# Placing the second run's attention and expert-choice steps in the software-pipelined schedule: a tapered offset in place of a constant one

A Trainium2 kernel in raw Bass, reviewed for correctness before it was run.

## The reference

~~~python
import math
import jax, jax.numpy as jnp
from jax import lax
import numpy as np
D_MODEL = 1024
BATCH = 1
SEQ = 256
DEPTH = 2
CHUNK = 64
Q_BLOCK = 128
SPARSE_Q_BLOCK = 64
TOKEN_BLOCK = 128
D_MIX = D_MODEL
DIFF_WIDTH = D_MIX // 2
DSA_WIDTH = D_MIX - DIFF_WIDTH
DIFF_HEAD_DIM = 64
DIFF_V_DIM = 2 * DIFF_HEAD_DIM
DIFF_HEADS = DIFF_WIDTH // DIFF_V_DIM
DSA_HEAD_DIM = 64
DSA_HEADS = DSA_WIDTH // DSA_HEAD_DIM
IDX_HEADS = 4
IDX_DIM = 64
IDX_TOPK_MAX = 256
DIFF_QK_COLS = DIFF_HEADS * 2 * DIFF_HEAD_DIM
DIFF_V_COLS = DIFF_HEADS * DIFF_V_DIM
DSA_COLS = DSA_HEADS * DSA_HEAD_DIM
IDX_Q_COLS = IDX_HEADS * IDX_DIM
IN_WIDTHS = (DIFF_QK_COLS, DIFF_QK_COLS, DIFF_V_COLS, DSA_COLS, DSA_COLS, DSA_COLS, IDX_Q_COLS, IDX_DIM, IDX_HEADS)
V_SEGMENTS = (2, 5)
IN_COLS = sum(IN_WIDTHS)
PEER_HEADS = 8
PEER_N_KEYS = 128
PEER_N_EXPERTS = PEER_N_KEYS * PEER_N_KEYS
PEER_QUERY_DIM = 256
PEER_HALF_DIM = PEER_QUERY_DIM // 2
PEER_TOPK = 16
PLE_DIM = 256
LN_EPS = 1e-5
DEEPNORM_ALPHA = (2 * DEPTH) ** 0.25
DEEPNORM_BETA = (8 * DEPTH) ** -0.25
NEG_INF = -1e30
kernel_name = "hybrid_diffattn_dsa_peer_deepnorm"
def layer_norm(x, g, b):
    xf = x.astype(jnp.float32)
    mu = jnp.mean(xf, axis=-1, keepdims=True)
    xc = xf - mu
    var = jnp.mean(xc * xc, axis=-1, keepdims=True)
    y = xc * lax.rsqrt(var + LN_EPS) * g.astype(jnp.float32) + b.astype(jnp.float32)
    return y.astype(x.dtype)
def rms_norm(x, g):
    xf = x.astype(jnp.float32)
    y = xf * lax.rsqrt(jnp.mean(xf * xf, axis=-1, keepdims=True) + LN_EPS)
    return y * g.astype(jnp.float32)
def alibi_slopes(n):
    return 2.0 ** (-8.0 * jnp.arange(1, n + 1, dtype=jnp.float32) / n)
def chunk_end(t):
    return (t // CHUNK + 1) * CHUNK
def diff_attention(q, k, v, lam, slopes):
    B, S, H = q.shape[:3]
    nb = S // Q_BLOCK
    scale = DIFF_HEAD_DIM ** -0.5
    kf = k.astype(jnp.float32)
    vf = v.astype(jnp.float32)
    key_pos = jnp.arange(S)
    q_blocks = jnp.moveaxis(q.reshape(B, nb, Q_BLOCK, H, 2, DIFF_HEAD_DIM), 1, 0)
    def block(args):
        qb, bi = args
        t = bi * Q_BLOCK + jnp.arange(Q_BLOCK)
        visible = key_pos[None, :] < chunk_end(t)[:, None]
        bias = -slopes[:, None, None] * jnp.abs(t[:, None] - key_pos[None, :]).astype(jnp.float32)
        s = jnp.einsum('bqhmd,bkhmd->bmhqk', qb.astype(jnp.float32), kf) * scale + bias
        s = jnp.where(visible, s, NEG_INF)
        a = jax.nn.softmax(s, axis=-1)
        w = a[:, 0] - lam * a[:, 1]
        return jnp.einsum('bhqk,bkhe->bqhe', w, vf)
    out = lax.map(block, (q_blocks, jnp.arange(nb)))
    return jnp.moveaxis(out, 0, 1).reshape(B, S, H, DIFF_V_DIM)
def indexed_sparse_attention(q, k, v, qi, ki, wi, slopes, topk):
    B, S, H, d = q.shape
    nb = S // SPARSE_Q_BLOCK
    scale = DSA_HEAD_DIM ** -0.5
    kf = k.astype(jnp.float32)
    vf = v.astype(jnp.float32)
    kif = ki.astype(jnp.float32)
    key_pos = jnp.arange(S)
    def to_blocks(a):
        return jnp.moveaxis(a.reshape((B, nb, SPARSE_Q_BLOCK) + a.shape[2:]), 1, 0)
    def block(args):
        qb, qib, wib, bi = args
        t = bi * SPARSE_Q_BLOCK + jnp.arange(SPARSE_Q_BLOCK)
        end = chunk_end(t)
        visible = key_pos[None, :] < end[:, None]
        dots = jax.nn.relu(jnp.einsum('bqjd,bsd->bqjs', qib.astype(jnp.float32), kif))
        iscore = jnp.einsum('bqj,bqjs->bqs', wib.astype(jnp.float32), dots)
        iscore = jnp.where(visible[None], iscore, NEG_INF)
        _, sel = lax.top_k(iscore, topk)
        valid = sel < end[None, :, None]
        kg = jax.vmap(lambda kk, ii: kk[ii])(kf, sel)
        vg = jax.vmap(lambda vv, ii: vv[ii])(vf, sel)
        s = jnp.einsum('bqhd,bqkhd->bhqk', qb.astype(jnp.float32), kg) * scale
        dist = jnp.abs(t[None, :, None] - sel).astype(jnp.float32)
        s = s - slopes[None, :, None, None] * dist[:, None]
        s = jnp.where(valid[:, None], s, NEG_INF)
        a = jax.nn.softmax(s, axis=-1)
        return jnp.einsum('bhqk,bqkhd->bqhd', a, vg)
    out = lax.map(block, (to_blocks(q), to_blocks(qi), to_blocks(wi), jnp.arange(nb)))
    return jnp.moveaxis(out, 0, 1).reshape(B, S, H, d)
def token_mixers(h, w_in, w_out, lam_vecs, subln_g, lam_init):
    B, S, _ = h.shape
    proj = h @ w_in
    split_points = np.cumsum(IN_WIDTHS)[:-1].tolist()
    dq, dk, dv, sq, sk, sv, iq, ik, iw = jnp.split(proj, split_points, axis=-1)
    lv = lam_vecs.astype(jnp.float32)
    lam = jnp.exp(jnp.sum(lv[0] * lv[1])) - jnp.exp(jnp.sum(lv[2] * lv[3])) + lam_init
    dq = dq.reshape(B, S, DIFF_HEADS, 2, DIFF_HEAD_DIM)
    dk = dk.reshape(B, S, DIFF_HEADS, 2, DIFF_HEAD_DIM)
    dv = dv.reshape(B, S, DIFF_HEADS, DIFF_V_DIM)
    a_out = diff_attention(dq, dk, dv, lam, alibi_slopes(DIFF_HEADS))
    a_out = rms_norm(a_out, subln_g) * (1.0 - lam_init)
    topk = min(IDX_TOPK_MAX, S // 4)
    sq = sq.reshape(B, S, DSA_HEADS, DSA_HEAD_DIM)
    sk = sk.reshape(B, S, DSA_HEADS, DSA_HEAD_DIM)
    sv = sv.reshape(B, S, DSA_HEADS, DSA_HEAD_DIM)
    iq = iq.reshape(B, S, IDX_HEADS, IDX_DIM) * (IDX_DIM ** -0.5)
    iw = iw * (IDX_HEADS ** -0.5)
    b_out = indexed_sparse_attention(sq, sk, sv, iq, ik, iw, alibi_slopes(DSA_HEADS), topk)
    mixed = jnp.concatenate([a_out.reshape(B, S, DIFF_WIDTH), b_out.reshape(B, S, DSA_WIDTH)], axis=-1)
    return mixed.astype(h.dtype) @ w_out
def peer_ffn(h, w_q, sub_keys, u_tab, v_tab):
    B, S, D = h.shape
    nb = (B * S) // TOKEN_BLOCK
    xb = h.reshape(nb, TOKEN_BLOCK, D)
    skf = sub_keys.astype(jnp.float32)
    def block(xt):
        q = (xt @ w_q).reshape(TOKEN_BLOCK, PEER_HEADS, 2, PEER_HALF_DIM).astype(jnp.float32)
        s = jnp.einsum('thcd,hckd->thck', q, skf)
        s1, i1 = lax.top_k(s[:, :, 0], PEER_TOPK)
        s2, i2 = lax.top_k(s[:, :, 1], PEER_TOPK)
        cand = (s1[..., :, None] + s2[..., None, :]).reshape(TOKEN_BLOCK, PEER_HEADS, PEER_TOPK * PEER_TOPK)
        cidx = (i1[..., :, None] * PEER_N_KEYS + i2[..., None, :]).reshape(TOKEN_BLOCK, PEER_HEADS, PEER_TOPK * PEER_TOPK)
        best, pos = lax.top_k(cand, PEER_TOPK)
        eidx = jnp.take_along_axis(cidx, pos, axis=-1)
        g = jax.nn.softmax(best, axis=-1)
        u = u_tab[eidx]
        act = jax.nn.gelu(jnp.einsum('thkd,td->thk', u, xt).astype(jnp.float32), approximate=False)
        vv = v_tab[eidx]
        return jnp.einsum('thk,thkd->td', (g * act).astype(xt.dtype), vv)
    out = lax.map(block, xb)
    return out.reshape(B, S, D)
def setup_inputs(seed: int = 0) -> dict:
    key = jax.random.key(seed)
    ks = jax.random.split(key, 20)
    f32 = jnp.float32
    x = jax.random.normal(ks[0], (BATCH, SEQ, D_MODEL), f32)
    p = jax.random.normal(ks[1], (DEPTH, BATCH, SEQ, PLE_DIM), f32)
    ln_in_g = 1.0 + 0.02 * jax.random.normal(ks[2], (D_MODEL,), f32)
    ln_in_b = 0.02 * jax.random.normal(ks[3], (D_MODEL,), f32)
    col_scale = jnp.concatenate([
        jnp.full((w,), DEEPNORM_BETA if i in V_SEGMENTS else 1.0, f32) for i, w in enumerate(IN_WIDTHS)])
    w_in = jax.random.normal(ks[4], (DEPTH, D_MODEL, IN_COLS), f32) * (D_MODEL ** -0.5) * col_scale
    w_out = jax.random.normal(ks[5], (DEPTH, D_MIX, D_MODEL), f32) * (D_MIX ** -0.5) * DEEPNORM_BETA
    diff_lambda = 0.1 * jax.random.normal(ks[6], (DEPTH, 4, DIFF_HEAD_DIM), f32)
    diff_subln_g = 1.0 + 0.02 * jax.random.normal(ks[7], (DEPTH, DIFF_V_DIM), f32)
    ln1_g = 1.0 + 0.02 * jax.random.normal(ks[8], (DEPTH, D_MODEL), f32)
    ln1_b = 0.02 * jax.random.normal(ks[9], (DEPTH, D_MODEL), f32)
    peer_wq = jax.random.normal(ks[10], (DEPTH, D_MODEL, PEER_HEADS * PEER_QUERY_DIM), f32) * (D_MODEL ** -0.5)
    peer_subkeys = jax.random.normal(ks[11], (DEPTH, PEER_HEADS, 2, PEER_N_KEYS, PEER_HALF_DIM), f32) * (PEER_HALF_DIM ** -0.5)
    peer_u = jax.random.normal(ks[12], (DEPTH, PEER_N_EXPERTS, D_MODEL), f32) * (D_MODEL ** -0.5)
    peer_v = jax.random.normal(ks[13], (DEPTH, PEER_N_EXPERTS, D_MODEL), f32) * (PEER_HEADS ** -0.5) * DEEPNORM_BETA
    ple_wg = jax.random.normal(ks[14], (DEPTH, D_MODEL, D_MODEL), f32) * (D_MODEL ** -0.5)
    ple_bg = 0.02 * jax.random.normal(ks[15], (DEPTH, D_MODEL), f32)
    ple_wp = jax.random.normal(ks[16], (DEPTH, PLE_DIM, D_MODEL), f32) * (PLE_DIM ** -0.5) * DEEPNORM_BETA
    ln2_g = 1.0 + 0.02 * jax.random.normal(ks[17], (DEPTH, D_MODEL), f32)
    ln2_b = 0.02 * jax.random.normal(ks[18], (DEPTH, D_MODEL), f32)
    return {"x": x, "p": p, "ln_in_g": ln_in_g, "ln_in_b": ln_in_b, "w_in": w_in, "w_out": w_out,
            "diff_lambda": diff_lambda, "diff_subln_g": diff_subln_g, "ln1_g": ln1_g, "ln1_b": ln1_b,
            "peer_wq": peer_wq, "peer_subkeys": peer_subkeys, "peer_u": peer_u, "peer_v": peer_v,
            "ple_wg": ple_wg, "ple_bg": ple_bg, "ple_wp": ple_wp, "ln2_g": ln2_g, "ln2_b": ln2_b}
def reference(x, p, ln_in_g, ln_in_b, w_in, w_out, diff_lambda, diff_subln_g, ln1_g, ln1_b,
              peer_wq, peer_subkeys, peer_u, peer_v, ple_wg, ple_bg, ple_wp, ln2_g, ln2_b):
    h = layer_norm(x, ln_in_g, ln_in_b)
    for i in range(DEPTH):
        lam_init = 0.8 - 0.6 * math.exp(-0.3 * i)
        mix = token_mixers(h, w_in[i], w_out[i], diff_lambda[i], diff_subln_g[i], lam_init)
        h = layer_norm(DEEPNORM_ALPHA * h + mix, ln1_g[i], ln1_b[i])
        r = DEEPNORM_ALPHA * h + peer_ffn(h, peer_wq[i], peer_subkeys[i], peer_u[i], peer_v[i])
        gate = jax.nn.sigmoid((r @ ple_wg[i] + ple_bg[i]).astype(jnp.float32)).astype(r.dtype)
        r = r + gate * (p[i] @ ple_wp[i])
        h = layer_norm(r, ln2_g[i], ln2_b[i])
    return h
_drawn_inputs = setup_inputs
def setup_inputs(seed=0):
    import zlib
    import numpy as np
    out = dict(_drawn_inputs(seed))
    spreads = {}
    factors = {'diff_subln_g': 5.968, 'ple_bg': 25.965}
    for name, (base, spread) in spreads.items():
        noise = np.random.default_rng([zlib.crc32(name.encode()), seed]).standard_normal(out[name].shape)
        drawn = base * np.exp(spread * noise) if base else spread * noise
        out[name] = __import__('jax').numpy.asarray(drawn.astype(out[name].dtype))
    for name, factor in factors.items():
        out[name] = (out[name] * factor).astype(out[name].dtype)
    return out
~~~

## The kernel before

This version failed with a data race:

~~~text
RaceCondition: Single-core race (core 0)
WRITE(ex) without proper synchronization with prior op WRITE(ex) which is Activation instruction #431, but this WRITE is only synchronized with Activation instructions through #415.
Prior Instruction I-3210 : ACT Activation out=[dt.float32@ex_set+1536:[[2048, 128], [1, 128]], dt.float32@den_set+6:[[8, 128], [1, 1]]] in=[dt.float32@sc_set+1536:[[2048, 128], [1, 128]], dt.float32@nmx_set+6:[[8, 128], [1, 1]], 0.125, 0] func=ActivationFunctionType.Exp  update:S[dexp_ready]++1
Current Instruction I-6149 : DVE TensorTensor out=[dt.float32@ex_set+1536:[[2048, 128], [1, 512]]] in=[dt.float32@posf_set+32:[[64, 128], [1, 32], [0, 16]], dt.float32@fixed_set+800:[[1280, 128], [0, 32], [1, 16]]] op=AluOpType.is_equal  update:S[dve_link]++1
~~~

Parts that the change does not touch are left out, as marked.

~~~python
from contextlib import ExitStack
import numpy as np
import concourse.bass as bass
from concourse import mybir
F32 = mybir.dt.float32
U32 = mybir.dt.uint32
ALU = mybir.AluOpType
ACT = mybir.ActivationFunctionType
AX = mybir.AxisListType
D = 1024
T = 128
SEQ = 256
TILES = SEQ // T
DEPTH = 2
KC = D // 128
CHUNK = 64
DH = 64
DIFF_HEADS, DSA_HEADS, IDX_HEADS = 4, 8, 4
DV = 128
TOPK = 64
PH = 8
NKEYS = 128
PK = 16
HALVES = 2 * PH
SLOTS = PH * PK
NEXP = NKEYS * NKEYS
PLE = 256
EPS = 1e-5
ALPHA = (2 * DEPTH) ** 0.25
SCALE = DH ** -0.5
FAR = 3.0e33
UNSEEN = 3.0e35
TAKEN = -3.0e38
LAM_INIT = [0.8 - 0.6 * float(np.exp(-0.3 * i)) for i in range(DEPTH)]
OWIN = 3396
RUNS = DEPTH * TILES
def slopes(n):
    return [2.0 ** (-8.0 * (i + 1) / n) for i in range(n)]
WRING = 8
U_SQ, U_IQ, U_IK, U_V, U_WO, U_WQ = 8, 16, 18, 19, 27, 35
U_SK = U_WQ + HALVES
MIX_UNITS = U_SK + 2
CLOSE_UNITS = 8 + 2
BANKS = 6
BLOCKS = 4
BT = T // BLOCKS
QUADS = SLOTS // 4
PAIRS = 2 * QUADS
RING = 8
GROUPS = [(0, 1), (1, 1), (2, 2), (4, 2), (6, 2)]
GS = 2 * PK
P_IN, P_LN1, P_LN2, P_BG, P_PAR, PROWS = 0, 2, 6, 10, 12, 16
S_PAR, S_G, S_B, S_BG = range(4)
# ... lines 54 to 59 left out
MIX = [Run("mix", n) for n in range(RUNS)]
CLOSE = [Run("close", n) for n in range(RUNS)]
def score_banks(run, part):
    name, i = part[:2], int(part[2])
    return [f"{name}{2 * i}", f"{name}{2 * i + 1}"] if i <= run.tile else []
def banks_of(run, part):
    if part[:2] in ("ds", "ss"):
# ... lines 67 to 69 left out
    if part in ("spt0", "spt1"):
        per = run.tile + 1
        return [f"spt{per * int(part[3]) + i}" for i in range(per)]
    if part[:2] in ("pq", "ps") or part[:4] == "perm":
        return [] if part[-1] == "b" else [part.rstrip("a")]
    if part[:2] == "hx":
        return [f"hx{part[2]}l", f"hx{part[2]}r"]
# ... lines 77 to 80 left out
            "rT": ["rT0", "rT1"], "g0a": ["gate0"], "g1a": ["gate1"], "ple": ["ple0", "ple1"]}.get(part, [])
def units_of(part):
    pairs = {"dq": 0, "dk": 4, "sq": U_SQ, "sk": U_SQ + 4, "dv": U_V, "sv": U_V + 4}
    if part[:2] in pairs and part[2:] in ("0", "1"):
        u = pairs[part[:2]] + 2 * int(part[2])
        return [u, u + 1]
    if part[:3] == "mix":
        u = U_WO + 4 * int(part[3]) + 2 * "ab".index(part[4])
        return [u, u + 1]
    if part[:2] == "pq":
        u = U_WQ + 2 * (GROUPS[int(part[2])][0] + "ab".index(part[3]))
        return [u, u + 1]
    if part in ("g0a", "g0b", "g1a", "g1b"):
        u = 4 * int(part[1]) + 2 * "ab".index(part[2])
        return [u, u + 1]
    return {"idx": [U_IQ, U_IQ + 1, U_IK], "ple": [8, 9], "ps0": [U_SK], "ps3": [U_SK + 1]}.get(part, [])
def loads_of(part, run):
    return [] if run is CLOSE[3] else units_of(part)
PROJECT_PLAN = [
    ("rows", None, 8, None), ("T", 10, 11, None), ("par", 10, 11, None), ("idx", 11, 12, None),
    ("dq0", 12, None, None), ("dq1", 12, 13, None), ("dk0", 13, None, None), ("dk1", 13, 14, None),
    ("sq0", 14, None, None), ("sq1", 14, 15, None),
]
ATTEND_PLAN = [
    ("ds0", 15, None, 17), ("ds1", 15, None, 18), ("ix", 16, 17, 19), ("sk0", 16, None, None), ("sk1", 17, 18, None),
    ("exps0", None, 18, None), ("exps1", None, 19, None), ("dv0", 17, None, None), ("dv1", 18, 19, None),
    ("sv0", 19, None, None), ("sv1", 19, 20, None),
    ("sel0", None, None, 20), ("wts0", None, None, 21), ("wts1", None, None, 22), ("sel1", None, None, 22),
    ("sel2", None, None, 23), ("sel3", None, None, 24), ("far", None, None, 24),
    ("dpt", 23, 24, None), ("ss0", 23, None, 25), ("ss1", 24, None, 26), ("dpv", 25, 26, None),
    ("sexp0", None, 26, None), ("sexp1", None, 27, None), ("rms", None, 28, 27), ("rms2", None, None, 29),
    ("spt0", 27, 28, None), ("spt1", 28, 29, None), ("spv", 30, None, None), ("merge", None, None, 32),
    ("mT0", 30, 31, None), ("gb0", 30, 31, None), ("gb1", 31, 32, None), ("mix0a", 32, None, None), ("mix1a", 32, None, None),
    ("mT1", 33, 34, None), ("mix0b", 34, None, None), ("mix1b", 35, None, None),
    ("n1a", None, 38, 37), ("n1b", None, None, 39), ("h1T", 40, 41, None),
    ("pq0a", 41, 42, None), ("ps0", 42, 43, None), ("pq1a", 43, 44, None), ("ps1", 44, 45, None),
    ("A0a", None, None, 44), ("B0a", None, None, 45), ("pq2a", 45, None, None), ("C0a", None, 47, 46), ("pq2b", 46, 47, None),
    ("A1a", None, None, 47), ("ps2", 47, 48, None), ("C0b", None, None, 48), ("pq3a", 48, None, None),
    ("B1a", None, None, 49), ("perm0", 49, None, 51), ("pq3b", 49, 50, None), ("C1a", None, 51, 50), ("ps3", 50, 51, None),
    ("C1b", None, None, 52), ("pq4a", 52, None, None), ("perm1", 53, None, 55), ("pq4b", 53, 54, None),
    ("A2a", None, None, 53), ("A2b", None, None, 54), ("ps4", 54, 55, None), ("B2a", None, None, 56), ("B2b", None, None, 57),
    ("C2a", None, 59, 58), ("C2b", None, None, 60), ("perm2", 61, None, 63), ("A3a", None, None, 61), ("A3b", None, None, 62),
    ("B3a", None, None, 64), ("B3b", None, None, 65), ("C3a", None, 67, 66), ("C3b", None, None, 68), ("perm3", 69, None, 71),
    ("A4a", None, None, 72), ("A4b", None, None, 73), ("B4a", None, None, 74), ("B4b", None, None, 75),
    ("C4a", None, 77, 76), ("C4b", None, None, 78), ("perm4", 79, None, 81),
]
TURN_PLAN = [
    ("hx0", 61, None, None), ("hx1", 62, None, None), ("hx2", 63, None, None),
    ("hx3", 64, None, None), ("hx", None, 64, None), ("init", 64, None, None),
]
CLOSE_PLAN = [
    ("crows", None, 0, None), ("rT", 0, 1, None), ("ple", 1, 2, None), ("g0a", 1, None, None), ("g0b", 2, 3, None),
    ("g1a", 3, None, None), ("g1b", 3, 4, None), ("gb0", 4, 5, None), ("gb1", 5, 6, None),
    ("blend0", None, None, 5), ("blend1", None, None, 6), ("n2a", None, 8, 7), ("n2b", None, None, 9),
]
LAST_PLE = [("ple", 1, 2, None)]
LAST_CLOSE = [
    ("taking", None, 0, None), ("rT", 0, 0, None), ("g0a", 0, None, None), ("g0b", 0, 0, None), ("g1a", 0, None, None), ("g1b", 0, 0, None),
    ("blend0", None, None, 0), ("blend1", None, None, 0), ("n2a", None, 0, 0), ("n2b", None, None, 0),
]
START_PE = ("T par idx dq0 dq1 dk0 dk1 ds0 ix sq0 sq1 sk0 sk1 dv0 dv1 ss0 dpt sv0 dpv sv1 mT0 mix0a mix1a spt0 spt1 spv mT1 "
            "mix0b mix1b h1T pq0a ps0 hx0 hx1 hx2 hx3 init pq1a ps1 perm0").split()
START_ACT = ("embed0 rows T par idx dq1 dk1 ix exps0 exps1 sq1 sk1 dv1 dpt dpv sexp0 sexp1 sv1 rms mT0 spt0 spt1 mT1 embed1 n1a "
             "h1T pq0a ps0 hx C0a pq1a ps1").split()
START_DVE = ("embed0 ds0 ix sel0 wts0 wts1 sel1 sel2 sel3 far ss0 rms rms2 merge embed1 n1a n1b A0a B0a C0a C0b perm0").split()
FIRST_PLAN = [
    ("pq2a", 0, None, None), ("pq2b", 1, 2, None), ("ps2", 2, 3, None), ("pq3a", 3, None, None), ("pq3b", 4, 5, None),
    ("ps3", 5, 6, None), ("pq4a", 6, None, None), ("pq4b", 7, 8, None), ("ps4", 8, 9, None),
    ("A1a", None, None, 0), ("B1a", None, None, 1), ("C1a", None, 2, 1), ("C1b", None, None, 2), ("perm1", 3, None, 4),
    ("A2a", None, None, 3), ("A2b", None, None, 4), ("B2a", None, None, 5), ("B2b", None, None, 6), ("C2a", None, 8, 7),
    ("C2b", None, None, 8), ("perm2", 9, None, 11), ("A3a", None, None, 11), ("A3b", None, None, 12), ("B3a", None, None, 13),
    ("B3b", None, None, 14), ("C3a", None, 16, 15), ("C3b", None, None, 16), ("perm3", 17, None, 19), ("A4a", None, None, 17),
    ("A4b", None, None, 18), ("B4a", None, None, 19), ("B4b", None, None, 20), ("C4a", None, 22, 21), ("C4b", None, None, 22),
    ("perm4", 23, None, 25),
]
PROJECT_FIRST, ATTEND_FIRST = -3, 6
def make_plan():
    plan = {e: [[] for _ in range(RUNS + 2)] for e in ("PE", "ACT", "DVE")}
    plan["PE"][0] = [(0, p, MIX[0]) for p in START_PE]
    plan["ACT"][0] = [(0, p, MIX[0]) for p in START_ACT]
    plan["DVE"][0] = [(0, p, MIX[0]) for p in START_DVE]
    def lay(phase, rows, run, shift=0):
        for part, *pairs in rows:
            for e, p in zip(("PE", "ACT", "DVE"), pairs):
                if p is not None:
                    p += shift
                    plan[e][phase + p // PAIRS].append((p % PAIRS, part, run))
    lay(1, FIRST_PLAN, MIX[0])
    for k in range(1, RUNS + 1):
        if k < RUNS:
            lay(k, TURN_PLAN, MIX[k])
        if k > 1:
            lay(k, CLOSE_PLAN, CLOSE[k - 2])
        if k == RUNS:
            lay(k, LAST_PLE, CLOSE[3])
        if k < RUNS:
            lay(k, PROJECT_PLAN, MIX[k], PROJECT_FIRST if k == 1 else 0)
            lay(k, ATTEND_PLAN, MIX[k], ATTEND_FIRST if k == 1 else 0)
    lay(RUNS + 1, LAST_CLOSE, CLOSE[3])
    for e in plan:
        for phase in range(1, RUNS + 1):
            plan[e][phase].sort(key=lambda x: x[0])
    return plan
PLAN = make_plan()
def pe_order():
    for phase in range(RUNS + 2):
        for p, part, run in PLAN["PE"][phase]:
            yield part, run
def count_uses():
    bank, unit, b, u = {}, {}, 0, 0
    for part, run in pe_order():
        for name in banks_of(run, part):
            bank[run.key, name] = (b % BANKS, b // BANKS)
            b += 1
        for k in loads_of(part, run):
            unit[run.key, k] = (u % WRING, u // WRING)
            u += 1
    for k in range(CLOSE_UNITS):
        unit[CLOSE[3].key, k] = unit[CLOSE[2].key, k]
    return bank, unit
BANK, UNIT = count_uses()
class Count:
    def __init__(self, sem):
        self.sem, self.n = sem, 0
    def one(self):
        self.n += 1
        return 1
def build(nc, t):
    x_d, out_d, uv_d, wmix_d, wclose_d, prm_d, pT_d, fixed_d = (
        t[k] for k in ("x", "out", "uv", "wmix", "wclose", "prm", "pT", "fixed"))
    ctx = ExitStack()
    with ctx:
        def sb(name, shape, dt=F32):
            return ctx.enter_context(nc.sbuf_tensor(name, shape, dt))
        def sem(name):
            return ctx.enter_context(nc.semaphore(name))
        rows = sb("rows", [128, RING, 2 * D])
        wring = sb("wring", [128, WRING, D])
        hx = sb("hx", [128, BLOCKS, D])
        dqT, dkT = sb("dqT", [128, 4, T]), sb("dkT", [128, 4, SEQ])
        sqT, skT = sb("sqT", [128, 4, T]), sb("skT", [128, 4, SEQ])
        iqT, ikT = sb("iqT", [128, 2, T]), sb("ikT", [128, SEQ])
        val = sb("val", [128, TILES, D])
        iw = sb("iw", [128, IDX_HEADS])
        h, res, mixed = (sb(n, [128, D]) for n in ("h", "res", "mixed"))
        xT, qT = sb("xT", [128, KC, T]), sb("qT", [128, KC, T])
        sc = sb("sc", [128, 8, SEQ])
        ex = sb("ex", [128, 8, SEQ])
        probsT = sb("probsT", [128, 16, T])
        prm = sb("prm", [PROWS, D])
        selrow = sb("selrow", [PROWS, 4, 128])
        dpar = sb("dpar", [128, 4 * DH + DV])
        pT = sb("pT", [128, RUNS, 2, T])
        fixed = sb("fixed", [128, FCOLS])
        dg, idg = sb("dg", [128, RING, BT]), sb("idg", [128, 2, 4, BT])
        far, iscore = sb("far", [128, SEQ]), sb("iscore", [128, SEQ])
        m8 = sb("m8", [128, 8])
        mx, nmx, den, rden = (sb(n, [128, 8]) for n in ("mx", "nmx", "den", "rden"))
        sden, snmx, smx, srd = (sb(n, [128, 8]) for n in ("sden", "snmx", "smx", "srd"))
        lamw, ssq = sb("lamw", [128, 8]), sb("ssq", [128, 8])
        stats, mv, rstd = sb("stats", [128, 2, 6]), sb("mv", [128, 2]), sb("rstd", [128, 3])
        v16 = sb("v16", [128, HALVES, PK])
        i16, i16f = sb("i16", [128, HALVES, PK], U32), sb("i16f", [128, HALVES, PK])
        best = sb("best", [128, 2, PK])
        pos, posb = sb("pos", [128, 2, PK], U32), sb("posb", [128, 2, GS], U32)
        posf, sel = sb("posf", [128, 2, GS]), sb("sel", [128, 2, GS])
        gexp, gsum = sb("gexp", [128, GS]), sb("gsum", [128, 2, 2])
        chosen = sb("chosen", [128, 2, GS])
        rows_of = sb("rows_of", [128, 2, SLOTS], U32)
        g_of = sb("g_of", [128, 2, SLOTS])
        dots, gel = sb("dots", [128, RING]), sb("gel", [128, RING])
        acc = ctx.enter_context(nc.psum_tensor("acc", [128, D], F32))
        banks = [ctx.enter_context(nc.psum_tensor(f"bank{i}", [128, 512], F32)) for i in range(BANKS)]
# ... lines 254 to 286 left out
        def walk(engine, part_of, pair_of):
            for phase in range(RUNS + 2):
                todo = PLAN[engine][phase]
                if not 1 <= phase <= RUNS:
                    for _, part, run in todo:
                        part_of(part, run)
                    continue
                for p in range(PAIRS):
                    for at, part, run in todo:
                        if at == p:
                            part_of(part, run)
                    pair_of(phase - 1, p // 2, p % 2)
        def full_at(run, name):
            b, before = BANK[run.key, name]
# ... lines 301 to 313 left out
        for part, run in pe_order():
            for k in loads_of(part, run):
                name = (closes if run.stage == "mix" else closes_c).get(k)
                if name is None:
                    n_used += 1
                    unit_done[UNIT[run.key, k]] = (unit_used, n_used)
                else:
                    unit_done[UNIT[run.key, k]] = full_at(run, name)
        @block.sync
        def _(sp):
            sp.dma_start(res[:], x_d[0]).then_inc(x0_landed, 16)
            sp.dma_start(fixed[:, 0:128], fixed_d[:, 0:128]).then_inc(ident_landed, 16)
            def unit(run, k):
                slot, before = UNIT[run.key, k]
                if before > 0:
                    sp.wait_ge(*unit_done[slot, before - 1])
                table = wmix_d if run.stage == "mix" else wclose_d
                sp.dma_start(wring[:, slot, :], table[run.layer, k]).then_inc(unit_landed[slot], 16)
            for part, run in pe_order():
                for k in loads_of(part, run):
                    unit(run, k)
                if part == "idx" and run is MIX[0]:
                    sp.dma_start(fixed[:, 128:FCOLS], fixed_d[:, 128:FCOLS]).then_inc(fixed_landed, 16)
                if part == "sk0" and run is MIX[0]:
                    sp.dma_start(hx[:, 1, :], x_d[1]).then_inc(x1_landed, 16)
                    sp.dma_start(rows[:, 7, :], prm_d[P_LN1:P_LN1 + 2, :].rearrange("a d -> (a d)")[None, :].broadcast_to([128, 2 * D])
                                 ).then_inc(ln1_landed, 16)
                    sp.dma_start(pT[:].rearrange("p n a k -> p n (a k)"), pT_d.rearrange("n p k -> p n k")).then_inc(pT_landed, 16)
# ... lines 342 to 349 left out
        def _(pool):
            for phase in range(RUNS):
                for q in range(QUADS):
                    for g, (h0, nh) in enumerate(GROUPS):
                        if q == 4 * h0:
                            pool.wait_ge(rows_picked, len(GROUPS) * phase + g + 1)
                    for c in range(BLOCKS):
                        k = 4 * (QUADS * phase + q) + c
                        slot = k % RING
                        if k >= RING and c % 2 == 0:
                            pool.wait_ge(pair_done, (k - RING) // 2 + 1)
                        pool.indirect_dma_start(
                            out=rows[:, slot, :], out_offset=None, in_=uv_d[phase // TILES],
                            in_offset=bass.IndirectOffsetOnAxis(ap=rows_of[:, phase % 2, 4 * q + c:4 * q + c + 1], axis=0),
                        ).then_inc(row_landed[slot], 16)
        @block.scalar
        def _(act):
            A = nc.scalar.activation
# ... lines 368 to 392 left out
            def part_of(part, run):
                n, tile = run.n, run.tile
                cols = slice(tile * T, tile * T + T)
                if part in ("embed0", "embed1", "n1a", "n2a"):
                    root()
                if part == "rows":
                    if n == 0:
                        act.wait_ge(ident_landed, 16)
# ... lines 401 to 437 left out
                if part in ("exps0", "exps1"):
                    half = int(part[4])
                    act.wait_ge(dmax_ready, n + n // 2 + 1 + half * tile)
                    for i in range(4 * half, 4 * half + 4):
# ... lines 442 to 449 left out
                if part in ("sexp0", "sexp1"):
                    half = int(part[4])
                    act.wait_ge(smax_ready, n + n // 2 + 1 + half * tile)
                    for i in range(4 * half, 4 * half + 4):
                        A(ex[:, i, 0:run.keys], sc[:, i, 0:run.keys], ACT.Exp, bias=snmx[:, i:i + 1], scale=SCALE,
                          accum_out=sden[:, i:i + 1]).then_inc(sexp_ready, 1)
                if part in ("spt0", "spt1"):
                    for name in banks_of(run, part):
                        take(run, name, quarter(probsT, int(name[3])))
                if part == "rms":
                    act.wait_ge(ms_ready, n + 1)
                    A(ssq[:, 4:8], ssq[:, 0:4], ACT.Sqrt).then_inc(rms_ready, 1)
                if part in ("gb0", "gb1"):
                    for name in banks_of(run, part):
                        take(run, name, quarter(probsT, int(name[2])))
                    if part == "gb1":
                        act.wait_ge(*taken_at(run, "gb2"))
                        act.wait_ge(*taken_at(run, "gb3"))
                        act.sem_inc(gb_ready, 1)
                if part in ("mT0", "mT1"):
                    take(run, part, quarter(xT, int(part[2])))
                if part == "h1T":
                    for i in range(2):
                        take(run, f"h1T{i}", quarter(qT, i))
                if part[:2] in ("pq", "ps"):
                    g = int(part[2])
                    h0, nh = GROUPS[g]
                    lists = probsT if part[:2] == "pq" else keys
                    take(run, part[:3], lists[:, 2 * h0:2 * h0 + 2 * nh, :].rearrange("p c t -> p (c t)"), slice(0, 2 * nh * T))
                if part[0] == "C":
                    g = int(part[1])
                    gs = PK * GROUPS[g][1]
                    act.wait_ge(best_ready, len(GROUPS) * n + g + 1)
# ... lines 483 to 488 left out
                if part in ("g0b", "g1b"):
                    i = int(part[1])
                    take(run, f"gate{i}", mixed[:, 512 * i:512 * i + 512], func=ACT.Sigmoid)
                if part == "ple" and run is CLOSE[3]:
# ... lines 493 to 506 left out
            def pair_of(phase, q, pair):
                Q = QUADS * phase + q
# ... lines 509 to 513 left out
                for j in range(2):
                    A(dg[:, s + j, :], idg[:, Q % 2, 2 * pair + j, :], ACT.Identity, scale=gel[:, s + j:s + j + 1]
                      ).then_inc(dg_ready, 1)
            act.dma_start(rows[:, 6, :], prm_d[P_IN:P_IN + 2, :].rearrange("a d -> (a d)")[None, :].broadcast_to([128, 2 * D])
                          ).then_inc(lnin_landed, 16)
            act.dma_start(prm[:], prm_d).then_inc(prm_landed, 16)
            walk("ACT", part_of, pair_of)
        @block.vector
        def _(dve):
            V = nc.vector
            L = Count(dve_link)
# ... lines 525 to 554 left out
            def top16(lists):
                for src, vals, idx in lists:
                    V.max(vals[:, 0:8], src).then_inc(L.sem, L.one())
                settle()
                for src, vals, idx in lists:
# ... lines 560 to 564 left out
                for src, vals, idx in lists:
                    V.max(vals[:, 8:16], src).then_inc(L.sem, L.one())
                settle()
                for src, vals, idx in lists:
                    V.max_index(idx[:, 8:16], vals[:, 8:16], src).then_inc(L.sem, L.one())
                settle()
            def pick(run, times):
                for i in range(times):
                    V.max(m8[:], iscore[:, 0:run.keys]).then_inc(L.sem, L.one())
                    settle()
                    V.match_replace(iscore[:, 0:run.keys], m8[:], iscore[:, 0:run.keys], TAKEN).then_inc(L.sem, L.one())
                    settle()
            def part_of(part, run):
                n, nk, tile = run.n, run.keys, run.tile
                per = 512 // nk
                if part == "embed0":
                    norm_a([half_of(res, 0), half_of(res, 1)], [[(x0_landed, 16)], []], h, params(rows[:, 6, :], 0), (lnin_landed, 16))
                    norm_b(h, params(rows[:, 6, :], D), h_ready)
                if part == "embed1":
                    x1 = hx[:, 1, :]
                    norm_a([half_of(x1, 0), half_of(x1, 1)], [[(x1_landed, 16)], []], res, params(rows[:, 6, :], 0), (lnin_landed, 16))
                    norm_b(res, params(rows[:, 6, :], D), x1_ready)
                if part == "ds0":
                    if n == 0:
# ... lines 589 to 594 left out
                if part in ("ds0", "ds1") and score_banks(run, part):
                    slope = slopes(DIFF_HEADS)
                    first = 4 * int(part[2])
                    for m, name in enumerate(score_banks(run, part)):
                        bk, taken = bank_of(run, name)
                        dve.wait_ge(*full_at(run, name))
                        for a in range(per):
                            hd = first // 2 + a
                            ins = V.scalar_tensor_tensor(sc[:, 2 * hd + m, 0:nk], distances(run), -slope[hd] / SCALE,
                                                         bk[:, nk * a:nk * a + nk], ALU.mult, ALU.add)
                            ins.then_inc(*((L.sem, L.one()) if a < per - 1 else (taken, 1)))
                    settle()
                    for name in score_banks(run, part):
                        dve.wait_ge(*taken_at(run, name))
                    maps = slice(first, first + 2 * per)
                    V.tensor_reduce(mx[:, maps], sc[:, maps, 0:nk], axis=AX.X, op=ALU.max).then_inc(L.sem, L.one())
                    settle()
                    V.tensor_scalar(nmx[:, maps], mx[:, maps], -SCALE, None, ALU.mult).then_inc(dmax_ready, 1)
                if part == "ix":
# ... lines 614 to 617 left out
                    for i in range(IDX_HEADS):
# ... lines 619 to 621 left out
                        ins = V.scalar_tensor_tensor(iscore[:, 0:nk], relu[:, nk * i:nk * i + nk], iw[:, j:j + 1],
                                                     far[:, 0:nk] if i == 0 else iscore[:, 0:nk], ALU.mult, ALU.add)
                        if i < IDX_HEADS - 1:
                            ins.then_inc(L.sem, L.one())
# ... lines 626 to 653 left out
                if part in ("ss0", "ss1") and score_banks(run, part):
                    slope = slopes(DSA_HEADS)
                    first = 4 * int(part[2])
                    if part == "ss0":
                        dve.wait_ge(far_done, n + 1)
                        dve.wait_ge(*taken_at(run, f"dpt{tile}"))
                    for m, name in enumerate(score_banks(run, part)):
                        bk, taken = bank_of(run, name)
                        dve.wait_ge(*full_at(run, name))
                        for a in range(per):
                            hd = first + 2 * a + m
                            ins = V.scalar_tensor_tensor(sc[:, hd, 0:nk], far[:, 0:nk], -slope[hd] / SCALE,
                                                         bk[:, nk * a:nk * a + nk], ALU.mult, ALU.add)
                            ins.then_inc(*((L.sem, L.one()) if a < per - 1 else (taken, 1)))
                    settle()
                    for name in score_banks(run, part):
                        dve.wait_ge(*taken_at(run, name))
                    heads = slice(first, first + 2 * per)
                    V.tensor_reduce(smx[:, heads], sc[:, heads, 0:nk], axis=AX.X, op=ALU.max).then_inc(L.sem, L.one())
                    settle()
                    V.tensor_scalar(snmx[:, heads], smx[:, heads], -SCALE, None, ALU.mult).then_inc(smax_ready, 1)
# ... lines 675 to 704 left out
                if part in ("n1a", "n1b"):
                    buf = rows[:, 7, :] if n == 0 else gb
                if part == "n1a":
                    if n:
                        gbs.one()
                    norm_a([bank_of(run, f"mix{i}")[0][:] for i in range(2)], [[full_at(run, f"mix{i}")] for i in range(2)], h,
                           params(buf, 0), (gb_ready, gbs.n) if n else (ln1_landed, 16))
                    settle()
                    for i in range(2):
# ... lines 714 to 716 left out
                if part[0] in "ABC" and part[1:2].isdigit():
                    choose(part[0], int(part[1]), part[2], run)
                if part[:4] == "perm":
                    g = int(part[4])
                    h0, nh = GROUPS[g]
                    gs = PK * nh
# ... lines 723 to 729 left out
                if part in ("blend0", "blend1"):
                    i = int(part[5])
                    dve.wait_ge(*taken_at(run, f"gate{i}"))
                    bk, taken = bank_of(run, f"ple{i}")
                    if run is CLOSE[3]:
                        dve.wait_ge(*taken_at(run, f"ple{i}"))
                        V.tensor_tensor(half_of(mixed, i), half_of(mixed, i), half_of(val[:, 0, :], i), ALU.mult).then_inc(L.sem, L.one())
                        settle()
                    else:
                        dve.wait_ge(*full_at(run, f"ple{i}"))
                        V.tensor_tensor(half_of(mixed, i), half_of(mixed, i), bk[:], ALU.mult).then_inc(taken, 1)
# ... lines 741 to 743 left out
                if part == "n2a":
                    if run is CLOSE[3]:
                        dve.wait_ge(out_stored, 16)
                    else:
                        gbs.one()
                    norm_a([half_of(res, 0), half_of(res, 1)], [[], []], h, params(gb, 0), (gb_ready, gbs.n))
                if part == "n2b":
                    norm_b(h, params(gb, D), h_ready if run.layer == 0 else blended)
            keys = ex[:].rearrange("p a k -> p (a k)").rearrange("p (c k) -> p c k", k=NKEYS)
            cand = sc[:].rearrange("p h (a b) -> p h a b", a=PK)
            def choose(step, g, which, run):
                n = run.n
                h0, nh = GROUPS[g]
                gs = PK * nh
                hd = h0 + "ab".index(which) if step in "AB" else h0
                if step == "A":
                    dve.wait_ge(*taken_at(run, f"ps{g}"))
# ... lines 761 to 801 left out
            def pair_of(phase, q, pair):
                Q = QUADS * phase + q
                if pair == 0:
                    if Q >= 2:
                        dve.wait_ge(dg_ready, 4 * (Q - 1))
                    V.tensor_tensor(idg[:, Q % 2], ident32[:, None, :].broadcast_to([128, 4, BT]),
                                    g_of[:, phase % 2, 4 * q:4 * q + 4, None].broadcast_to([128, 4, BT]), ALU.mult).then_inc(idg_ready, 1)
                for c in range(2 * pair, 2 * pair + 2):
                    k = 4 * Q + c
                    s = k % RING
                    if q == 0:
                        dve.wait_ge(hx_ready, BLOCKS * phase + c + 1)
                    dve.wait_ge(row_landed[s], 16 * (k // RING + 1))
                    V.tensor_tensor_reduce(out=rows[:, s, 0:D], in0=rows[:, s, 0:D], in1=hx[:, c, :], scale=1.0, scalar=0.0,
                                           op0=ALU.mult, op1=ALU.add, accum_out=dots[:, s:s + 1]).then_inc(dot_ready, 1)
            walk("DVE", part_of, pair_of)
        @block.tensor
        def _(pe):
            MM = nc.tensor.matmul
# ... lines 821 to 840 left out
            def by_columns(run, name, units, first, last, src):
                bk, full = bank(run, name) if units[0] == first else opened(run, name)
                for k in units:
                    w = unit(run, k)
# ... lines 845 to 850 left out
            def by_tokens(run, name, units, first, extra=None):
                bk, full = bank(run, name) if units[0] == first else opened(run, name)
                if units[0] == first and extra is not None:
                    MM(bk[:], extra[0], extra[1], start=True, stop=False)
                for k in units:
                    w = unit(run, k)
                    q = k - first
                    for c in range(2):
                        ins = MM(bk[:], xT[:, 2 * q + c, :], w[:, 512 * c:512 * c + 512],
                                 start=(q == 0 and c == 0 and extra is None), stop=(q == 3 and c == 1))
                    ins.then_inc(full if q == 3 else unit_used, 1)
            def part_of(part, run):
                n, nk, tile = run.n, run.keys, run.tile
                per = 512 // nk
                if part == "T":
                    if n == 0:
                        pe.wait_ge(ident_landed, 16)
                    src = res if n == 1 else h
                    before = {0: 0, 1: 0, 2: 2, 3: 4}[n]
                    ready = x1_ready if n == 1 else h_ready
                    transposes(run, ["hT0", "hT1"], lambda c: src[:, T * c:T * c + T], [(ready, before + 1), (ready, before + 2)])
                if part == "par":
                    if n == 0:
                        pe.wait_ge(prm_landed, 16)
                    pe.wait_ge(rows_ready, n + 1 + max(0, n - 1))
                    bk, full = bank(run, "par")
                    MM(bk[:, 0:4 * DH + DV], selrow[:, S_PAR, :], prm[:, 0:4 * DH + DV], start=True, stop=True).then_inc(full, 1)
# ... lines 878 to 900 left out
                if part in ("ds0", "ds1", "ss0", "ss1"):
                    q_of, k_of = (dqT, dkT) if part[0] == "d" else (sqT, skT)
                    for m, name in enumerate(score_banks(run, part)):
                        bk, full = bank(run, name)
                        rows64 = slice(DH * m, DH * m + DH)
                        for a in range(per):
                            b = 2 * int(part[2]) + a
                            ins = MM(bk[:, nk * a:nk * a + nk], q_of[rows64, b, :], k_of[rows64, b, 0:nk], start=True, stop=True)
                        ins.then_inc(full, 1)
# ... lines 910 to 930 left out
                if part in ("spt0", "spt1"):
                    half = int(part[3])
                    pe.wait_ge(sexp_ready, 8 * n + 4 * half + 4)
                    names = banks_of(run, part)
# ... lines 935 to 948 left out
                if part in ("gb0", "gb1"):
                    pe.wait_ge(rows_ready, n + 1 + max(0, n - 1) if run.stage == "mix" else 3 + 2 * n)
                    for name in banks_of(run, part):
                        i = int(name[2])
                        bk, full = bank(run, name)
                        MM(bk[:], selrow[:, S_G + i // 2, :], prm[:, 512 * (i % 2):512 * (i % 2) + 512], start=True, stop=True
# ... lines 955 to 961 left out
                if part[:3] == "mix":
                    i = int(part[3])
                    if i == 0:
                        pe.wait_ge(*taken_at(run, "mT0" if part[4] == "a" else "mT1"))
                    src = res if n == 1 else h
                    by_tokens(run, f"mix{i}", units_of(part), U_WO + 4 * i, (ident_a, src[:, 512 * i:512 * i + 512]))
                if part == "h1T":
                    transposes(run, ["h1T0", "h1T1"], lambda c: h[:, T * c:T * c + T], [(h1_ready, 2 * n + 1), (h1_ready, 2 * n + 2)])
                if part[:2] == "pq":
                    g = int(part[2])
                    h0, nh = GROUPS[g]
                    if part == "pq0a":
# ... lines 974 to 978 left out
                if part[:2] == "ps":
                    g = int(part[2])
                    h0, nh = GROUPS[g]
                    pe.wait_ge(*taken_at(run, f"pq{g}"))
# ... lines 983 to 988 left out
                if part[:4] == "perm":
                    g = int(part[4])
                    gs = PK * GROUPS[g][1]
                    pe.wait_ge(chosen_ready, len(GROUPS) * n + g + 1)
# ... lines 993 to 1001 left out
                if part in ("g0a", "g0b", "g1a", "g1b"):
                    i = int(part[1])
                    if part == "g0a":
                        pe.wait_ge(*taken_at(run, "rT0"))
# ... lines 1006 to 1016 left out
                if part in ("hx0", "hx1", "hx2", "hx3"):
                    c = int(part[2])
                    pe.wait_ge(h1_ready, 2 * n + 2)
                    pe.wait_ge(fixed_landed, 16)
# ... lines 1021 to 1030 left out
            def pair_of(phase, q, pair):
                Q = QUADS * phase + q
                pe.wait_ge(dg_ready, 4 * Q + 2 * pair + 2)
                for i in range(2):
                    for c in range(2 * pair, 2 * pair + 2):
                        s = (4 * Q + c) % RING
                        ins = MM(acc[BT * c:BT * c + BT, 512 * i:512 * i + 512], dg[:, s, :],
                                 rows[:, s, D + 512 * i:D + 512 * i + 512], start=False, stop=False, skip_group_check=True)
                ins.then_inc(pair_done, 1)
            walk("PE", part_of, pair_of)
def kernel(x, p, ln_in_g, ln_in_b, w_in, w_out, diff_lambda, diff_subln_g, ln1_g, ln1_b, peer_wq, peer_subkeys,
# ... lines 1042 to 1082 left out
    spread = [np.tile(eye[:, BT * c:BT * c + BT], (1, 4)) for c in range(BLOCKS)]
    fixed = np.concatenate([eye, ALPHA * eye, *spread, np.tile(np.eye(BT), (4, 1)), np.tile(np.arange(PK), (128, 1)),
                            np.tile(PK * np.arange(PK), (128, 1)), dist[0:T, 0:T], dist[T:SEQ], *iws], axis=1).astype(np.float32)
# ... lines 1086 to 1089 left out
    t = {k: nc.dram_tensor(k + "_dram", v.shape, F32, kind="ExternalInput").ap() for k, v in arrays.items()}
    t["uv"] = [t["uv0"], t["uv1"]]
    t["out"] = nc.dram_tensor("out_dram", (TILES, T, D), F32, kind="ExternalOutput").ap()
# ... lines 1093 to 1096 left out
~~~

## The change

The first run's leftover expert-choice work sits at the front of phase 1, so the second run's attention has to start six pairs late. The change keeps that delay for the early steps and lets it shrink by one every three positions from position 53 on, reaching zero at 68. The tail of the second run then lands where the later runs' tails land, clear of the third run's attention, which reuses the same score and exponent buffers. `lay` now takes a position function instead of a constant shift.

~~~diff
--- before.py
+++ after.py
@@ -152,19 +152,22 @@
     ("B3b", None, None, 14), ("C3a", None, 16, 15), ("C3b", None, None, 16), ("perm3", 17, None, 19), ("A4a", None, None, 17),
     ("A4b", None, None, 18), ("B4a", None, None, 19), ("B4b", None, None, 20), ("C4a", None, 22, 21), ("C4b", None, None, 22),
     ("perm4", 23, None, 25),
 ]
-PROJECT_FIRST, ATTEND_FIRST = -3, 6
+def project_first(p):
+    return p - 3
+def attend_first(p):
+    return p + max(0, min(6, 6 - (p - 50) // 3))
 def make_plan():
     plan = {e: [[] for _ in range(RUNS + 2)] for e in ("PE", "ACT", "DVE")}
     plan["PE"][0] = [(0, p, MIX[0]) for p in START_PE]
     plan["ACT"][0] = [(0, p, MIX[0]) for p in START_ACT]
     plan["DVE"][0] = [(0, p, MIX[0]) for p in START_DVE]
-    def lay(phase, rows, run, shift=0):
+    def lay(phase, rows, run, moved=int):
         for part, *pairs in rows:
             for e, p in zip(("PE", "ACT", "DVE"), pairs):
                 if p is not None:
-                    p += shift
+                    p = moved(p)
                     plan[e][phase + p // PAIRS].append((p % PAIRS, part, run))
     lay(1, FIRST_PLAN, MIX[0])
     for k in range(1, RUNS + 1):
         if k < RUNS:
@@ -173,10 +176,10 @@
             lay(k, CLOSE_PLAN, CLOSE[k - 2])
         if k == RUNS:
             lay(k, LAST_PLE, CLOSE[3])
         if k < RUNS:
-            lay(k, PROJECT_PLAN, MIX[k], PROJECT_FIRST if k == 1 else 0)
-            lay(k, ATTEND_PLAN, MIX[k], ATTEND_FIRST if k == 1 else 0)
+            lay(k, PROJECT_PLAN, MIX[k], project_first if k == 1 else int)
+            lay(k, ATTEND_PLAN, MIX[k], attend_first if k == 1 else int)
     lay(RUNS + 1, LAST_CLOSE, CLOSE[3])
     for e in plan:
         for phase in range(1, RUNS + 1):
             plan[e][phase].sort(key=lambda x: x[0])
~~~

## The check

The check is the build for the chip, then a run in the instruction-level simulator with its race detector on. The run must end, and the outputs must be finite and agree with the reference within bounds. The ways it can end:

A. it passes
B. a data race: two accesses to the same memory (SBUF, PSUM or DRAM) that nothing orders, a PSUM bank conflict among them
C. a semaphore race: a wait that different increments can meet, or an increment or clear that is not ordered with a wait and can change what the wait sees
D. deadlock or hang: instructions wait on each other for ever, whether the build finds the cycle, the simulator stops, or the run times out
E. NaN or inf turns up in an output or on the way
F. wrong values: finite, but they differ from the reference by more than the check allows
G. a read of memory that was never written or still holds another tile's data, or an access out of bounds
H. the build refuses the kernel: no space, an operand or instruction that the hardware rules do not allow, or a check of the builder such as low-precision accumulation
I. the chip stops the program with an error

## The review, before the run

**The old race.** `ex` is also `keys`, and group 4 owns `keys[12:16]`, which is elements 1536 to 2047.
- The reported DVE `is_equal` covers exactly that range, so it belongs to a C4 step.
- With the constant +6, run 1's C4a and C4b sat at DVE 82 and 84, which is phase 2 pairs 18 and 20.
- Run 2's `ds0` is at DVE 17 and its exponentials at ACT 18 and 19, so ACT could write `ex` while C4 was still to come.

**New positions.** `p + max(0, min(6, 6 - (p - 50) // 3))` gives +6 up to 52, +5 for 53–55, +4 for 56–58, +3 for 59–61, +2 for 62–64, +1 for 65–67, and 0 from 68.
- C4a and C4b move to DVE pairs 12 and 14 of phase 2, and perm4 to 17.
- At 17, perm4 was laid at k=1 and `ds0` at k=2. The sort is stable, so perm4 and all of C4 precede `ds0`.
- `exps0` and `exps1` wait on `dmax_ready`, which `ds0` raises, so the `ex` writes are now ordered. The reuse of `sc` (`cand`) in B4 is closed the same way.

**Collapsed positions.** The map is monotone but merges 52/53, 55/56, 58/59, 61/62, 64/65 and 67/68, so list order decides ties.
- DVE: C1b then A2a (58), perm1 then B2a (60), A3a then A3b (64), B3a then B3b (66). Each keeps its former order.
- PE: pq4a, perm1, pq4b (58), also unchanged.
- ACT: pq4b 59, ps4 60, C2a 62, C3a 68. C3a now falls after `g0b` and before `g1b`; no dependency visible in the shown code conflicts with that.

**Double buffers.** perm0, perm1, perm2 and perm3 still run on DVE before C1b, C2b, C3b and C4b, so `chosen` stays safe. `gexp` is single, but ACT waits for `best_ready` of the next group, which DVE raises after the previous C b-step.

**Banks.** Numbering from pq3, the PE order is pq3 0, perm0 1, ps3 2, pq4 3, perm1 4, ps4 5, hx0–hx3 6–13, perm2 14, rT 15–16, ple 17–18, gates 19–20, gb0 and gb1 21–22, perm3 23, gb2 and gb3 24–25. This assumes `init` uses no bank.
- perm2 needs hx1l, which ACT takes in `hx` at pair 0.
- gate1 needs perm2, taken by DVE at pair 1.
- perm3 needs ple0, taken by blend0 at DVE 5.
- gb2 needs ple1, taken by blend1 at DVE 6, while PE stands at 5. DVE can reach it: rows for pair 5 need only pair 1 done.
- From rT onward this is the relative order that phase 3 uses.

**Tight waits.** PE perm1 at 58 waits for C1b at DVE 58. C1b needs ACT C1a at 57 and DVE pair 57, whose rows need only pair 53. DVE C3b at phase 2 pair 4 waits for ACT C3a at pair 4. ACT gets there after `g0b`, which needs PE pair 2. Neither is a cycle.

**Pool.** `rows_picked` is met early: perm0 at 57, perm1 at 60, perm2 at phase 2 pair 1 (needed by quad 8), perm3 at 7 (quad 16), perm4 at 17 (quad 24).

**Weight ring and counts.** Slots, `unit_done`, `BANK` and `UNIT` are all rebuilt from `pe_order`, so they follow the new order. `rows_ready` and `gb_ready` order is untouched. `moved=int` leaves other plans as they were, and the `None` guard still precedes the call.

**Least trusted place.** The phase 1 to phase 2 seam, where perm2 on PE now stands between `init` and `rT`, together with the later phases that the old failure may have hidden. The last close reuses the previous close's weight slots, and the lines that protect them are not shown. The change does not touch that code, and the arithmetic is unchanged.

Chances: A 0.73, B 0.11, C 0.03, D 0.05, E 0.01, F 0.04, G 0.01, H 0.01, I 0.01.

Forecast: A

## The result

The version failed with a data race.

~~~text
RaceCondition: Single-core race (core 0)
WRITE(wring) without proper synchronization with prior op READ(wring) which is PE instruction #2874, but this WRITE is only synchronized with PE instructions through #2866. The current op is SDMA packets on HWDGE queue of SP (qSPDynamicHW) engines 0,1,2,3,4,5,6,7,8,9,10,11,12,13,14,15 (#246 on engine 0).
Prior Instruction I-11933 :  PE Matmult wait:S[unit_landed0]>=480 out=[dt.float32@bank3_set:[[512, 128], [1, 512]]] in=[dt.float32@wring_set:[[8192, 128], [1, 512]], dt.float32@pT_set+768:[[1024, 128], [1, 128]]] start_tensor_calc=True stop_tensor_calc=False tile_size=(128, 128) tile_position=(0, 0) 
Current Instruction I-531 :  SP DMACopy wait:S[bank_full0]>=42 out=[dt.float32@wring_set:[[8192, 128], [1, 1024]]] in=[dt.float32@wclose_dram_set+2097152:[[1024, 128], [1, 1024]]] queue=qSPDynamicHW mode=Copy oob_is_err=True cce_op=AluOpType.bypass single_packet=False ant_dge_precooked=True  update:S[unit_landed0]+=16
~~~

## The repair

A later version passed the same check. Against the failing version:

~~~diff
--- before.py
+++ after.py
@@ -315,19 +315,19 @@
         closes_c = {3: "gate0", 7: "gate1", 8: "ple0", 9: "ple1"}
         unit_done, n_used = {}, 0
         for part, run in pe_order():
             for k in loads_of(part, run):
                 name = (closes if run.stage == "mix" else closes_c).get(k)
                 if name is None:
                     n_used += 1
                     unit_done[UNIT[run.key, k]] = (unit_used, n_used)
                 else:
-                    unit_done[UNIT[run.key, k]] = full_at(run, name)
+                    unit_done[UNIT[run.key, k]] = full_at(CLOSE[3] if run is CLOSE[2] else run, name)
         @block.sync
         def _(sp):
             sp.dma_start(res[:], x_d[0]).then_inc(x0_landed, 16)
             sp.dma_start(fixed[:, 0:128], fixed_d[:, 0:128]).then_inc(ident_landed, 16)
             def unit(run, k):
                 slot, before = UNIT[run.key, k]
                 if before > 0:
                     sp.wait_ge(*unit_done[slot, before - 1])
                 table = wmix_d if run.stage == "mix" else wclose_d
~~~

## Why

**Two runs read one load.** `count_uses` ends with `unit[CLOSE[3].key, k] = unit[CLOSE[2].key, k]`, and `loads_of` returns `[]` for `CLOSE[3]`. The last close therefore loads nothing and reads the weights that `CLOSE[2]` loaded. Those slots may be refilled only after both runs have read them.

**Ten units in eight slots.** In phase 4 the PE order of the relevant parts is:
1. `ple` of `CLOSE[2]`, loading units 8 and 9
2. `g0a`, loading 0 and 1
3. `ple` of `CLOSE[3]`, from `LAST_PLE`, loading nothing
4. `g0b`, loading 2 and 3
5. `g1a`, loading 4 and 5
6. `g1b`, loading 6 and 7

`LAST_PLE` is laid after `CLOSE_PLAN` at the same position 1, and the sort is stable, so its `ple` follows `g0a`. `WRING` is 8, so units 6 and 7 land in the slots of units 8 and 9.

**The numbers match the message.**
- Each mix run loads 53 units and each earlier close 10. That makes 4 × 53 + 2 × 10 = 232 loads before these, and 232 = 29 × 8. Unit 8 is slot 0, use 29, whose landing count is 16 × 30 = 480, the PE wait `S[unit_landed0]>=480`.
- Unit 6 is load 240: slot 0, use 30. The DMA source offset 2097152 is layer 1 (1310720) plus 6 × 131072, which is unit 6.
- The read takes `pT_set+768`, which is 3 × 256, so it belongs to run 3, the last close.
- Starting from bank 0, `ple0` and `ple1` of `CLOSE[2]` take banks 0 and 1, `gate0` takes bank 2, and `ple0` of `CLOSE[3]` takes bank 3. The message shows `bank3_set`.

**The missing order.** The table is filled by `unit_done[UNIT[run.key, k]] = full_at(run, name)`, where `run` is the run that loads. For unit 8 that is `full_at(CLOSE[2], "ple0")`, printed as `S[bank_full0]>=42`. It proves only that `CLOSE[2]` has finished with the slot. The last close reads it some instructions later (#2874 against #2866), and nothing makes the DMA wait for that. Unit 7 into slot 1 has the same gap behind `ple1`; the tool stopped before reporting it.

**Not caused by the change.** The diff moves only rows of run 1's `ATTEND_PLAN`; its projection keeps the shift of -3. The close plans, the ring size, the 232 loads ahead and this wait are the same in the earlier version. Its run stopped on the `ex` race in phase 2. The new run got as far as phase 4, so the old race no longer came first.

**The repair.** Its one changed line uses `full_at(CLOSE[3] if run is CLOSE[2] else run, name)`. The loads of units 6 and 7 now wait for the last close's `ple0` and `ple1`. Those matmuls come later on PE than those of `CLOSE[2]`, so one wait covers both readers. This is a cure: the missing edge is added. It adds no cycle, because that `ple` stands before `g1b` in PE order and needs neither unit 6 nor unit 7. The line also alters the entries for `gate0` and `gate1`, but nothing waits on them: the 242 loads end at slots 0 and 1 of use 30, so the other slots are never refilled.

The reported order is read first, write second. The evidence does not show whether the simulated values were wrong.

## On a chip

Harm is possible on a chip: if the weights of unit 6 land before the last close's `ple` matmul has read slot 0, that matmul multiplies by gate weights and the output for the second token tile is wrong. The Trainium skill's architecture overview says that engines synchronise only through semaphores, and the printed wait does not cover this read. Whether the timing would ever let the DMA win is not run.

## The review in hindsight

The review named the right place and then dropped it: "The last close reuses the previous close's weight slots, and the lines that protect them are not shown. The change does not touch that code". The left-out lines hold `closes_c`, so the exact bank name could not be read. The decisive line was printed, however: `unit_done[UNIT[run.key, k]] = full_at(run, name)`, inside a loop over `loads_of(part, run)`. That loop yields nothing for `CLOSE[3]`, so no entry made there names its reads. An entry would cover them if it named a bank of `CLOSE[2]` that PE fills after them, such as `gate0`; the bank that unit 8 itself feeds is filled before them.

The paragraph "Slots, `unit_done`, `BANK` and `UNIT` are all rebuilt from `pe_order`, so they follow the new order" took rebuilding for correctness. It checked that the table follows the schedule, but not that each entry names the last reader of the slot. Comparing `CLOSE_UNITS = 8 + 2` with `WRING = 8` shows that the close overwrites its own first two units. `LAST_PLE` in the same phase shows the second reader in between.

That the change leaves the code alone was no ground for trust. The earlier run had stopped in phase 2, so phase 4 had never been checked by any run shown. The analysis of the `ex` race and of the moved parts is not contradicted by the result.

## What to carry to other kernels

When one load serves two consumers, the wait that frees its slot must cover the later consumer's read too; a table filled only from the run that loads names none of that consumer's events, so check each entry against it. Compare the number of units a stage loads with the ring size: if it is larger, the stage refills its own slots while a second reader may still need them. A run that stops at its first race says nothing about what comes later, so after such a fix review the unchanged later stages as if they were new.
